# A change to a kernel

A Trainium2 kernel in raw Bass. Each change is traced through the code before it is run; then its result is given, and at the end why.

## The inputs

From the reference program:

~~~python
D_MODEL = 1024
BATCH = 1
SEQ = 256
DEPTH = 2
CHUNK = 64
Q_BLOCK = 128
EPS = 1e-6
A_HEADS = 4
A_QK_DIM = 32
A_V_DIM = 64
B_HEADS = 6
B_DIM = 64
CONV_WIDTH = 4
C_HEADS = 6
C_Q_LORA = 192
C_KV_LORA = 128
C_NOPE = 64
C_ROPE = 32
C_V_DIM = 64
ROPE_THETA = 10000.0
D_MIX = A_HEADS * A_V_DIM + B_HEADS * B_DIM + C_HEADS * C_V_DIM
IN_SIZES = (A_HEADS * A_QK_DIM, A_HEADS * A_QK_DIM, A_HEADS * A_QK_DIM, A_HEADS * A_QK_DIM, A_HEADS * A_V_DIM,
            B_HEADS * B_DIM, B_HEADS * B_DIM, B_HEADS * B_DIM, B_HEADS * B_DIM, B_HEADS, B_HEADS,
            C_Q_LORA, C_KV_LORA, C_ROPE)
IN_WIDTH = sum(IN_SIZES)
D_FF = 3584
N_EXPERTS = 8
TOP_K = 2
EXPERT_BLOCK = 256
kernel_name = "hybrid_hymba_diff_mlstm_mla_moe_block"
~~~

The reference program's inputs, by name, type and shape:

~~~text
x: float32 [1, 256, 1024]
c: float32 [1, 1024]
positions: int32 [1, 256]
w_ada: float32 [2, 2, 1024, 3072]
b_ada: float32 [2, 2, 3072]
g_norm: float32 [2, 4, 1024]
w_in: float32 [2, 1024, 2668]
w_out: float32 [2, 1024, 1024]
lam_q1: float32 [2, 32]
lam_k1: float32 [2, 32]
lam_q2: float32 [2, 32]
lam_k2: float32 [2, 32]
g_diff: float32 [2, 64]
w_conv: float32 [2, 4, 768]
b_conv: float32 [2, 768]
b_igate: float32 [2, 6]
b_fgate: float32 [2, 6]
g_mlstm: float32 [2, 384]
g_q_lat: float32 [2, 192]
g_kv_lat: float32 [2, 128]
w_uq: float32 [2, 192, 576]
w_ukv: float32 [2, 128, 768]
w_gate_d: float32 [1, 1024, 3584]
w_up_d: float32 [1, 1024, 3584]
w_down_d: float32 [1, 3584, 1024]
w_router: float32 [1, 1024, 8]
b_router: float32 [1, 8]
w_gate_e: float32 [1, 8, 1024, 3584]
w_up_e: float32 [1, 8, 1024, 3584]
w_down_e: float32 [1, 8, 3584, 1024]
~~~

## The kernel

This version passes the check below. Parts that the changes do not touch are left out, as marked.

~~~python
from contextlib import ExitStack
import numpy as np
import concourse.bass as bass
from concourse import mybir
F32 = mybir.dt.float32
I32 = mybir.dt.int32
U32 = mybir.dt.uint32
ALU = mybir.AluOpType
ACT = mybir.ActivationFunctionType
AX = mybir.AxisListType
P = 128
T, D, L = 256, 1024, 2
TB = T // P
KD = D // P
CHUNK, EPS = 64, 1e-6
AH, AQ, AV = 4, 32, 64
BH, BD, CW = 6, 64, 4
# ... lines 18 to 20 left out
COL_Q, COL_VA, COL_QK, COL_VB, COL_OB, COL_LAT = 0, 512, 768, 1536, 1920, 2304
IN_W = 2668
# ... lines 23 to 34 stand in the diff
PI_2 = float(np.float32(np.floor((TWO_PI - PI_1) * 2 ** 22) / 2 ** 22))
PI_3 = float(np.float32(TWO_PI - PI_1 - PI_2))
PI_LOW = 3.1415925
def const_table():
# ... lines 39 to 49 left out
    f = (10000.0 ** (-np.arange(0, CR, 2) / CR)).astype(np.float32)
    t[CN:CN + CR, C_FREQ] = np.concatenate([f, f])
# ... lines 52 to 75 stand in the diff
SC_LAYER = ([("a", u) for u in range(8)] + [("rot", i) for i in range(4)] + [("c", u) for u in range(6)]
            + [(k, h) for h in range(BH) for k in ("w", "s")])
TR_LAYER = (["lx", "lz", "lf", "at0", "at1", "at2", "at3", "ao"] + [f"pt{u}" for u in range(6)]
            + ["gt", "co0", "co1", "bo0", "bo1", "ada", "mt0", "mt1", "mt2", "mt3"])
class Ring:
# ... lines 81 to 84 left out
    def bank(self, name):
        return self.at[name] % self.n
    def full(self, name):
# ... lines 88 to 101 stand in the diff
    names = []
    for l in range(L):
        names += [("pre", 2 * l), ("c", l), ("a", l), ("b", l), ("post", 2 * l), ("pre", 2 * l + 1), ("post", 2 * l + 1)]
    return names
def build(nc, ap, out):
    uses = weight_uses()
    n_before = len(uses)
    slot_of = [u % SLOTS for u in range(n_before + USES)]
    assert USES % SLOTS == 0
    use_at = {u: i for i, u in enumerate(uses)}
# ... lines 112 to 117 stand in the diff
            return ctx.enter_context(nc.sbuf_tensor(name, shape, dt))
        def ps(name, shape):
            return ctx.enter_context(nc.psum_tensor(name, shape, F32))
        def sem(name):
            return ctx.enter_context(nc.semaphore(name))
        Y = ps("Y", [P, 4, 512])
        PG = ps("PG", [P, 2, 512])
        TRB = ps("TRB", [P, 2, 512])
        pj = [Y[:, 0, :], Y[:, 1, :]]
        sc = [Y[:, 2, :], Y[:, 3, :], PG[:, 0, :], PG[:, 1, :]]
        tr = [TRB[:, 0, :], TRB[:, 1, :]]
        Yf = Y[:, :, :].rearrange("p b c -> p (b c)")
        Yk = Yf.rearrange("p (k t) -> p k t", k=KD)
        ring = sb("ring", [P, SLOTS, KD, SW])
        xT = sb("xT", [P, KD, T])
        hT = sb("hT", [P, KD, T])
        scr = sb("scr", [P, KD, T])
        tok = sb("tok", [P, TB, D])
# ... lines 136 to 144 stand in the diff
        lam_in = sb("lam_in", [AQ, 4, L])
        lam_pr = sb("lam_pr", [AQ, 2, L])
        lam_e = sb("lam_e", [P, 2, L])
        lam_v = sb("lam_v", [P, L, 2])
        gq = sb("gq", [P, L, 2])
        gdr = sb("gdr", [P, L])
        gd = sb("gd", [P, L])
# ... lines 152 to 161 stand in the diff
        posi = sb("posi", [P, T], I32)
        ss = sb("ss", [P, 4])
        red = sb("red", [P, 12])
# ... lines 165 to 171 left out
        arena = sb("arena", [P, ARENA])
        cnt = sb("cnt", [P, NE], I32)
        ix8 = sb("ix8", [P, TB, NE], U32)
        top = {"mixer": 0, "ffn": 0}
        def cut(user, *dims):
            n = int(np.prod(dims))
            a = arena[:, top[user]:top[user] + n]
            top[user] += n
            return shaped(a, *dims)
        def shaped(a, *dims):
            if len(dims) == 2:
                a = a.rearrange("p (a b) -> p a b", a=dims[0])
            if len(dims) == 3:
                a = a.rearrange("p (a b c) -> p a b c", a=dims[0], b=dims[1])
            return a
        wuq = cut("mixer", 2, CH * (CN + CR))
# ... lines 188 to 193 stand in the diff
        ckT = cut("mixer", T)
        zT = cut("mixer", T)
        qall = cut("mixer", CH, T)
        kall = cut("mixer", CH, T)
        vc = cut("mixer", TB, CH * CV)
        E = cut("mixer", 4, 2 * T)
        aA = cut("mixer", 2, 3 * P)
        aT = cut("mixer", AH, 3 * P)
        conv_at = top["mixer"]
# ... lines 203 to 212 stand in the diff
        hb = shaped(E.rearrange("p a b -> p (a b)")[:, 0:TB * BH * BD], TB * BH, BD)
        scrf = scr[:, :, :].rearrange("p k t -> p (k t)")
        qks = scr[:, 0:6, :]
        kro = scr[:, 6, :]
# ... lines 217 to 234 left out
        ident = con[:, C_ID:C_ID + P]
# ... lines 236 to 238 left out
        gn = pcol[:, 0, 0:64].rearrange("p (l s k) -> p l s k", l=L, s=4)
        wc = pcol[:, 0, 64:112].rearrange("p (l j i) -> p l j i", l=L, j=CW)
        bc = pcol[:, 0, 112:124].rearrange("p (l i) -> p l i", l=L)
        bada = pcol[:, 1, 0:96].rearrange("p (n k) -> p n k", n=2 * L)
        craw = pcol[:, 1, 96:104]
# ... lines 244 to 265 left out
        param_in = sem("param_in")
# ... lines 267 to 273 stand in the diff
        pj_free = [sem(f"pj_free{i}") for i in range(2)]
        sc_full = sem("sc_full")
        sc_free = [sem(f"sc_free{i}") for i in range(4)]
        tr_full = sem("tr_full")
        tr_free = [sem(f"tr_free{i}") for i in range(2)]
        y_full = sem("y_full")
        y_quarter = sem("y_quarter")
# ... lines 281 to 287 stand in the diff
        x_upd = sem("x_upd")
        ccol_ready = sem("ccol_ready")
# ... lines 290 to 313 left out
        gu_full = sem("gu_full")
        silu_done = sem("silu_done")
        act_ready = sem("act_ready")
        down_done = sem("down_done")
# ... lines 318 to 330 left out
        def use_wait(eng, u):
            eng.wait_ge(landed[slot_of[u]], 16 * (u // SLOTS + 1))
        def per_bank(n):
            return 4 if n <= P else 2
        def ye(n, k):
# ... lines 336 to 351 stand in the diff
                i_ = Y[:, h, 0:4 * n].rearrange("p (k t) -> p k t", k=4)
# ... lines 353 to 366 left out
        def tr_done(*name):
            name = name if len(name) > 1 else name[0]
            return tr_free[TR.bank(name)], TR.before(name) + 1
# ... lines 370 to 374 left out
        def _(sp):
            w_in, w_out = ap["w_in"], ap["w_out"]
            def cols(w, c, n):
                return w[:, c:c + n].rearrange("(k p) c -> p k c", p=P)
            def rows(w, s):
# ... lines 380 to 388 stand in the diff
                    return (y_full, 2 + a) if b == D // SW - 1 else (out_read, (D // SW - 1) * a + b + 1)
                return (down_done if kind == "down" else gu_full), 2 * b + 2
            for u, (kind, a, b) in enumerate(uses):
                if u >= SLOTS:
                    sp.wait_ge(*last_reader(*uses[u - SLOTS]))
# ... lines 394 to 408 left out
                sp.dma_start(slot, src).then_inc(landed[slot_of[u]], 16)
# ... lines 410 to 413 left out
            with sp.Fori(0, NE) as e:
                for i in range(USES):
                    s, kind = i // 3, i % 3
# ... lines 417 to 425 left out
                    sp.dma_start(slot, src).then_inc(landed[slot_of[n_before + i]], 16)
# ... lines 427 to 430 left out
        def _(pe):
            mm = nc.tensor.matmul
# ... lines 433 to 442 left out
            def take_tr(name):
                b = TR.bank(name)
                if TR.before(name):
                    pe.wait_ge(tr_free[b], TR.before(name))
                return tr[b]
            def stats(which, n, q):
                bank = take_tr((which, n))
# ... lines 450 to 475 stand in the diff
                for m in range(2):
                    for k in range(KD):
                        last = mm(bank[:, m * T:m * T + n], ring[:, slots[m], k, half * P:(half + 1) * P],
                                  rhs[:, k, 0:n], start=(k == 0), stop=(k == KD - 1))
                return last
            def down_tile(n, slot, half, tile, view):
                w = ring[:, slot, :, :].rearrange("p k c -> p (k c)").rearrange("p (f c) -> p f c", f=2)
                q = per_bank(n)
                for k in range(KD):
                    last = mm(view(k), w[:, half, k * P:(k + 1) * P], act[:, tile % 2, 0:n],
                              start=(tile == 0 and k % q == 0), stop=(tile == FT - 1), skip_group_check=True)
                return last
            def mixer(l):
                def slot(name, c):
                    u = use_at[(name, l, c)]
                    use_wait(pe, u)
# ... lines 492 to 662 left out
                for h in range(BH):
# ... lines 664 to 668 left out
                    mm(bank[:, T:T + P], ident, caus, start=False, stop=True,
                       skip_group_check=True).then_inc(sc_full, 1)
# ... lines 671 to 675 left out
                pe.wait_ge(*tr_done("pt4", l))
                pe.wait_ge(*tr_done("pt5", l))
                pe.wait_ge(*pj_done("uv0", l))
                pe.wait_ge(*pj_done("uv1", l))
                for b in range(TB):
# ... lines 681 to 686 left out
                    last.then_inc(tr_full, 1)
# ... lines 688 to 691 left out
                for b in range(TB):
                    bank = take_tr((f"bo{b}", l))
                    for h in range(BH):
                        o = bank[:, h * (BD + 1):(h + 1) * (BD + 1)]
                        for kb in range(b + 1):
# ... lines 697 to 703 stand in the diff
                        pe.wait_ge(tok_ready, l + 1)
# ... lines 705 to 709 left out
                    last.then_inc(tr_full, 1)
                pe.wait_ge(*tr_done("mt2", l))
                pe.wait_ge(*tr_done("mt3", l))
# ... lines 713 to 716 left out
                for c in range(D // SW):
                    s = slot("out", c)
                    for j in range(2):
                        for k in range(KD):
                            last = mm(Yk[:, 2 * c + j, :], ring[:, s, k, j * P:(j + 1) * P], mixT[:, k, :],
# ... lines 722 to 728 stand in the diff
            bank = take_tr("lam")
            pe.wait_ge(lam_prod, 2)
            mm(bank[:, 0:2 * L], ones[0:AQ, :], lam_pr[:, :, :].rearrange("p a l -> p (a l)"),
               start=True, stop=True).then_inc(tr_full, 1)
            pe.wait_ge(x_in, 16)
            for k in range(KD):
# ... lines 735 to 761 stand in the diff
            stats("pst", 2, 5)
            stats("st", 3, 6)
            pe.wait_ge(h_ready, 4 * KD)
            bank = take_tr("router")
# ... lines 766 to 769 left out
            last.then_inc(tr_full, 1)
# ... lines 771 to 781 left out
            mm(bank[:, 2 * NE:3 * NE], ones[:, :], Mm[:, 1, :], start=False, stop=True).then_inc(tr_full, 1)
            pe.wait_ge(htok_ready, 4)
            for b in range(2):
                pe.wait_ge(tr_free[b], tr_before_experts[b])
            for b in range(2):
                pe.sem_inc(ax_free[b], AX_F)
            with pe.Fori(0, NE) as e:
                n_tok = pe.value_load(cnt[0:1, bass.ds(e, 1)], min_val=0, max_val=T)
                def expert(n):
# ... lines 791 to 812 left out
                    for t in range(FT + 1):
                        if t < FT:
                            s, half = t // 2, t % 2
                            us = [n_before + 3 * s + m for m in range(2)]
# ... lines 817 to 821 left out
                        if t >= 1:
                            s, half = (t - 1) // 2, (t - 1) % 2
# ... lines 824 to 860 left out
        def _(act_e):
            ae = act_e
            def run(out_, in_, func, **kw):
                return nc.scalar.activation(out_, in_, func, **kw)
# ... lines 865 to 868 left out
            def squares_pre(n):
                for j in range(4):
# ... lines 871 to 874 left out
                    run(scr[:, 2 * j:2 * j + 2, :], xT[:, 2 * j:2 * j + 2, :], ACT.Square).then_inc(sq_ready, 1)
            def shift(n):
                for k in range(KD):
                    ae.wait_ge(hx_ready, KD * n + k + 1)
                    run(hT[:, k, :], hT[:, k, :], ACT.Identity, bias=mod[:, n, k:k + 1]).then_inc(h_ready, 1)
            def squares_post(n, ready, value):
                ae.wait_ge(ready, value)
# ... lines 882 to 889 stand in the diff
                    return pj[PJ.bank((name, l))], pj_free[PJ.bank((name, l))]
                def tr_item(name):
                    ae.wait_ge(tr_full, TR.full((name, l)))
                    return tr[TR.bank((name, l))], tr_free[TR.bank((name, l))]
                def exps(kind, u):
# ... lines 895 to 900 left out
                    if kind == "c" and u >= 4:
                        ae.wait_ge(tr_full, TR.full((f"pt{u - 4}", l)))
# ... lines 903 to 908 left out
                for b in range(TB):
# ... lines 910 to 913 left out
                    run(sqj[:, o + CQL:o + CQL + CKV], bank[:, 12 + CQL:12 + CQL + CKV], ACT.Square,
                        scale=CKV ** -0.5, accum_out=ss[:, 2 + b:3 + b]).then_inc(free, 1)
                bank, free = pj_item("a0")
                run(qkA[:, 0:2, :], bank.rearrange("p (a t) -> p a t", a=2), ACT.Copy, scale=SC_A).then_inc(free, 1)
# ... lines 918 to 956 left out
                ae.wait_ge(tr_full, TR.full(("ao", l)))
                run(sqj[:, 0:2 * T], bank, ACT.Square).then_inc(ao_sq, 1)
                def pt(u):
# ... lines 960 to 962 left out
                    run(PT[:, p, o:o + n], bank[:, 0:n], ACT.Copy).then_inc(free, 1)
# ... lines 964 to 971 left out
                ae.wait_ge(*tr_done("gt", l))
                for h in range(BH):
                    name = (("w", h), l)
                    bank = sc[SC.bank(name)]
                    ae.wait_ge(sc_full, SC.full(name))
# ... lines 977 to 980 left out
                        bias=aK[:, BH + h:BH + h + 1]).then_inc(sc_free[SC.bank(name)], 1)
# ... lines 982 to 987 stand in the diff
                run(mixT[:, 6:8, :], bank.rearrange("p (a t) -> p a t", a=2), ACT.Copy).then_inc(free, 1)
            with nc.allow_non_contiguous_dma(reason="a few hundred single parameters, once"):
                for dst, src in params:
                    ae.dma_start(dst, src).then_inc(param_in, 16)
# ... lines 992 to 998 stand in the diff
            ae.wait_ge(tr_full, TR.full("lam"))
            run(lam_e[:, :, :], tr[TR.bank("lam")][:, 0:2 * L].rearrange("p (a l) -> p a l", a=2),
                ACT.Exp).then_inc(tr_free[TR.bank("lam")], 1)
# ... lines 1002 to 1007 stand in the diff
            squares_post(0, y_full, 2)
            squares_pre(1)
            shift(1)
            for t in range(FT):
                ae.wait_ge(gu_full, t + 1)
# ... lines 1013 to 1018 stand in the diff
            shift(2)
            mixer(1)
# ... lines 1021 to 1024 left out
            for q in range(4):
                run(tok[:, q // 2, (q % 2) * 512:(q % 2 + 1) * 512], Y[:, q, :], ACT.Copy).then_inc(htok_ready, 1)
            ae.wait_ge(gap_ready, 1)
            run(gt2[:, :, 1], gt2[:, :, 0], ACT.Exp).then_inc(gap_exp, 1)
            ae.wait_ge(*tr_done("rank"))
            ae.wait_ge(yacc_zero, 2)
            with ae.Fori(0, NE) as e:
                n_tok = ae.value_load(cnt[0:1, bass.ds(e, 1)], min_val=0, max_val=T)
                def expert(n):
# ... lines 1034 to 1036 left out
                    for i in (0, 2):
                        bank = item(i)
                        run(mixT[:, 2 * i:2 * i + 2, 0:n], bank.rearrange("p (a t) -> p a t", a=2)[:, :, 0:n],
                            ACT.Copy).then_inc(ax_free[0], 1)
# ... lines 1041 to 1044 left out
                    for t in range(FT):
                        ae.wait_ge(gu_full, e * FT + (FT + t + 1))
                        ae.wait_ge(act_ready, e * FT + (FT + t - 1))
                        run(sg[:, t % 2, 0:n], PG[:, t % 2, 0:n], ACT.Silu).then_inc(silu_done, 1)
                    ae.wait_ge(down_done, e * FT + 2 * FT)
# ... lines 1050 to 1061 left out
            for q in range(4):
                run(tok[:, q // 2, (q % 2) * 512:(q % 2 + 1) * 512], Y[:, q, :], ACT.Copy).then_inc(out_ready, 1)
        @block.vector
        def _(ve):
            V = nc.vector
            steps = [0]
            def mark(ins):
                ins.then_inc(dve_seq, 1)
                steps[0] += 1
                return ins
            def settle():
                ve.wait_ge(dve_seq, steps[0])
            def tr_item(*name):
                name = name if len(name) > 1 else name[0]
                ve.wait_ge(tr_full, TR.full(name))
# ... lines 1077 to 1115 stand in the diff
                    return pj[PJ.bank((name, l))], pj_free[PJ.bank((name, l))]
                def negmaxes(kind, *units):
                    for u in units:
                        name = ((kind, u), l)
                        i, keys = (u if kind == "a" else 8 + u), (u % 2 + 1) * P
                        ve.wait_ge(sc_full, SC.full(name))
                        bank = sc[SC.bank(name)].rearrange("p (a t) -> p a t", a=2)
                        V.tensor_reduce(nm[:, i, :], bank[:, :, 0:keys], AX.X, ALU.max, negate=True).then_inc(negmax, 1)
                def combine(h):
                    for b in range(TB):
                        ve.wait_ge(*sc_done("a", 2 * h + b, l))
                    if h >= 2:
                        ve.wait_ge(tr_full, TR.full((f"at{h - 2}", l)))
# ... lines 1129 to 1143 left out
                mark(V.memset(raw[:, :, 0:CW - 1], 0.0))
                mark(V.memset(vbx[:, :, :, BD:BD + 1].rearrange("p b h o -> p (b h) o"), 1.0))
# ... lines 1146 to 1152 stand in the diff
                V.tensor_copy(va, bank.rearrange("p (a t) -> p a t", a=2)).then_inc(free, 1)
                r = root(("c", l))
# ... lines 1155 to 1166 left out
                V.tensor_scalar(g_i[0:BH, :], bank[0:BH, T:2 * T], bg[:, l, 0:1], None, ALU.add).then_inc(free, 1)
                bank, free = tr_item("lf", l)
                V.tensor_scalar(g_f[0:BH, :], bank[0:BH, 0:T], bg[:, l, 1:2], None, ALU.add).then_inc(free, 1)
                ve.wait_ge(*tr_done("lf", l))
# ... lines 1171 to 1182 left out
                G = slice(0, BH)
# ... lines 1184 to 1200 left out
                for i in range(4):
                    name = (("rot", i), l)
                    ve.wait_ge(sc_full, SC.full(name))
# ... lines 1204 to 1209 left out
                    V.tensor_tensor(dst, bank, qcos[R, 2 * i:2 * i + nh, :], ALU.add).then_inc(sc_free[SC.bank(name)], 1)
# ... lines 1211 to 1227 left out
                for b in range(TB):
                    bank, free = pj_item(f"vb{b}")
                    V.tensor_copy(vbx[:, b, :, 0:BD], bank[:, 0:BH * BD].rearrange("p (h d) -> p h d", h=BH)).then_inc(free, 1)
# ... lines 1231 to 1237 stand in the diff
                V.tensor_tensor(tok[:, :, 0:AH * AV].rearrange("p b (h d) -> p b h d", h=AH),
                                bank.rearrange("p (b h d) -> p b h d", b=TB, h=AH), r, ALU.mult).then_inc(free, 1)
# ... lines 1240 to 1249 left out
                for h in range(BH):
                    name = (("s", h), l)
                    ve.wait_ge(sc_full, SC.full(name))
# ... lines 1253 to 1271 left out
                ve.wait_ge(*tr_done("gt", l))
# ... lines 1273 to 1278 left out
                for b, (bank, free) in enumerate(bo):
                    r = rden[:, b * BH:(b + 1) * BH].rearrange("p (h o) -> p h o", o=1).to_broadcast([P, BH, BD])
                    V.tensor_tensor(hb[:, b * BH:(b + 1) * BH, :], bank[:, :, 0:BD], r, ALU.mult).then_inc(free, 1)
# ... lines 1282 to 1292 stand in the diff
                    last = V.scalar_tensor_tensor(mixT[:, 2 + j, :], bank[:, j * T:(j + 1) * T], gml[:, l, j:j + 1],
                                                  obt[:, j, :], ALU.mult, ALU.mult)
# ... lines 1295 to 1333 left out
            ve.wait_ge(*tr_done("lam"))
            for l in range(L):
                mark(V.tensor_tensor(lam_v[:, l, 1:2], lam_e[:, 1, l:l + 1], lam_e[:, 0, l:l + 1], ALU.subtract))
            settle()
# ... lines 1338 to 1344 stand in the diff
            post(0)
            ve.wait_ge(x_upd, KD)
            pre(1)
            for t in range(FT):
                ve.wait_ge(silu_done, t + 1)
# ... lines 1350 to 1356 stand in the diff
            mixer(1)
            post(2)
# ... lines 1359 to 1361 left out
            V.tensor_tensor(lg, bank[:, 0:TB * NE].rearrange("p (b e) -> p b e", b=TB),
                            rbias[:, :].rearrange("p (o e) -> p o e", o=1).to_broadcast([P, TB, NE]), ALU.add).then_inc(free, 1)
            ve.wait_ge(*tr_done("router"))
# ... lines 1365 to 1396 left out
            with ve.Fori(0, NE) as e:
# ... lines 1398 to 1406 left out
                def expert(n):
# ... lines 1408 to 1418 left out
                    for t in range(FT):
                        ve.wait_ge(silu_done, e * FT + (FT + t + 1))
                        ve.wait_ge(down_done, e * FT + (FT + t - 1))
                        V.tensor_tensor(act[:, t % 2, 0:n], PG[:, t % 2, T:T + n], sg[:, t % 2, 0:n],
                                        ALU.mult).then_inc(act_ready, 1)
                    ve.wait_ge(down_done, e * FT + 2 * FT)
# ... lines 1425 to 1431 left out
                    for i in range(10, 14):
                        bank = item(i)
                        o = yacc[:, 2 * (i - 10):2 * (i - 10) + 2, :]
                        V.tensor_tensor(o, o, bank.rearrange("p (a t) -> p a t", a=2), ALU.add).then_inc(ax_free[i % 2], 1)
# ... lines 1436 to 1438 left out
            ve.sem_inc(yacc_ready, 4 * NE)
            post(3)
        @block.gpsimd
# ... lines 1442 to 1451 stand in the diff
                    G.tensor_tensor(xT[:, k, :], xT[:, k, :], scr[:, k, :], ALU.add).then_inc(x_upd, 1)
            def mixer(l):
                for b in range(TB):
                    po.wait_ge(*pj_done(f"lat{b}", l))
                G.tensor_copy(latn[:, :, 320:352], lat[:, :, LATW - CR:LATW]).then_inc(kr_ready, 1)
                po.wait_ge(mean_ready, 3 * l + 1)
                po.wait_ge(kr_ready, l + 1)
# ... lines 1459 to 1461 left out
                po.wait_ge(*pj_done("uq1", l))
                po.wait_ge(*pj_done("uq2", l))
                po.wait_ge(rope_set, 2)
                po.wait_ge(rstd_ready, RS[("c", l)] + 1)
                G.tensor_tensor(qcos[R, 0:CH, :], qall[R, :, :], cs.to_broadcast([CR, CH, T]), ALU.mult).then_inc(qcos_ready, 1)
                G.tensor_tensor(qcos[R, CH, :], zT[R, :], cos[R, :], ALU.mult).then_inc(qcos_ready, 1)
                po.wait_ge(*sc_done("rot", 3, l))
                po.wait_ge(qcos_ready, 2 * (l + 1))
                G.tensor_copy(kall[R, :, :], kro[R, :].rearrange("p (o t) -> p o t", o=1).to_broadcast([CR, CH, T])).then_inc(rope_done, 1)
                po.wait_ge(obt_tanh, l + 1)
                po.wait_ge(rope_done, l + 1)
                G.tensor_scalar(obt, obt, 1.0, 0.5, ALU.add, ALU.mult).then_inc(obt_ready, 1)
                po.wait_ge(mean_ready, 3 * l + 2)
                roots(("a", l), 8)
                po.wait_ge(mean_ready, 3 * l + 3)
# ... lines 1477 to 1483 stand in the diff
                norm_roots("post", 2 * l)
                update(2 * l)
                norm_roots("pre", 2 * l + 1)
                if l == 1:
                    G.memset(yacc, 0.0).then_inc(yacc_zero, 1)
                    G.memset(yeT, 0.0).then_inc(yacc_zero, 1)
# ... lines 1490 to 1507 left out
~~~

## The check

Each version is built for the chip and then run in the instruction-level simulator with its race detector on. The run must end, and the outputs must be finite and agree with the reference within bounds. A version can fail by a data race, a semaphore race, a deadlock, NaN or inf, wrong values, a read of memory that it has not written, or a refusal by the build. The simulator fills memory that was never written with NaN and refuses most reads of bytes that still belong to an earlier tile. The race detector takes semaphore waits and drains, with what follows from them, as order. Queue order serves between TensorE's matmuls and transposes, except in the row-tile case below; on another engine it does not order a compute instruction's write after an earlier compute instruction's read, whatever the distance. It also counts as data races, when nothing orders them, two engines on one PSUM bank and 32-partition quadrant, reads included; two matmuls from different row tiles of one tiling mode into one bank and quadrant; and two Pool instructions in which different Q7 cores both read or both write the same 16 partitions, the cores being counted from each operand's start partition. A wait on an engine's compute instruction covers its earlier compute instructions. Most reads of SBUF or PSUM bytes last written under another tensor's name are refused, padding included.

## Change 1, to the kernel above

~~~diff
--- before.py
+++ after.py
@@ -23,12 +23,12 @@
 LATW = IN_W - COL_LAT
 LAM0 = [0.8 - 0.6 * float(np.exp(-0.3 * l)) for l in range(L)]
 SC_A, SC_B, SC_C = AQ ** -0.5, BD ** -0.5, (CN + CR) ** -0.5
-ARENA = 24800
+ARENA = 24096
 SLOTS, SW = 7, 256
 FT = FF // P
 STAGES = FT // 2
 USES = 3 * STAGES
-NVAR = (64, 128, 192, 256)
+NVAR = (128, 192, 256)
 C_ID, C_TRI, C_CAUS, C_MU, C_MK, C_IOTA, C_ROT, C_FREQ, C_END = 0, 128, 256, 384, 512, 640, 896, 928, 929
 TWO_PI = 2.0 * np.pi
 PI_1 = 6.28125
@@ -52,24 +52,28 @@
     return t
 def weight_uses():
     uses = []
-    def ada(n):
-        uses.extend(("ada", n, c) for c in range(3 * D // SW))
+    def ada(batch):
+        uses.extend(("ada", n, 4 * g + c) for n, g in batch for c in range(4))
     def mixer(l):
         for c, w in W_IN_ORDER:
             uses.append(("in", l, (c, w)))
-        ada(2 * l + 1)
+        ada(ADA_MIXER[l])
         uses.extend(("out", l, c) for c in range(D // SW))
-    ada(0)
+    ada(ADA_START)
     mixer(0)
     for s in range(STAGES):
-        uses.extend((kind, 0, s) for kind in ("gate", "up", "down"))
-    ada(2)
+        uses.extend([("gate", 0, s), ("up", 0, s)])
+        if s % 2:
+            ada([ADA_DENSE[s // 2]])
+        uses.append(("down", 0, s))
     mixer(1)
     return uses
 W_IN_ORDER = [(COL_LAT, 256), (COL_LAT + 256, LATW - 256), (COL_Q, 256), (COL_Q + 256, 256), (COL_VA, 256),
               (COL_QK, 256), (COL_QK + 256, 256), (COL_QK + 512, 256), (COL_OB, 256), (COL_OB + 256, 128),
               (COL_VB, 256), (COL_VB + 256, 128)]
-N_ADA = 3 * D // SW
+ADA_START = [(0, 0), (0, 1)]
+ADA_MIXER = [[(0, 2), (1, 0), (1, 1)], []]
+ADA_DENSE = [(1, 2)] + [(n, g) for n in (2, 3) for g in range(3)]
 IN_ITEM = dict(zip(W_IN_ORDER, ["lat1", "lat1", "a0", "a1", "va", "qk0", "qk1", "qk2", "ob0", "ob1", "vb1", "vb1"]))
 PJ_LAYER = ["lat0", "lat1", "a0", "a1", "va", "qk0", "uq0", "uq1", "uq2", "uk0", "uk1", "uk2", "uv0", "uv1",
             "qk1", "qk2", "ob0", "ob1", "vb0", "vb1"]
@@ -88,14 +92,26 @@
         return self.at[name] + 1
     def before(self, name):
         return self.at[name] // self.n
+ROW_SLOT = {x: i % 2 for i, x in enumerate(ADA_START + ADA_MIXER[0] + ADA_DENSE + ADA_MIXER[1])}
+def ada_steps(n):
+    steps = [(0, j) for j in range(min(n, 2))]
+    for j in range(n):
+        steps.append((1, j))
+        if j + 2 < n:
+            steps.append((0, j + 2))
+    return steps
 def tr_names():
-    names = ["param1", "param2", "lam", ("ada", 0)]
+    def ada(batch):
+        return [(("ada", "adat")[i], *batch[j]) for i, j in ada_steps(len(batch))]
+    names = ["param1", "param2", "lam"] + ada(ADA_START)
     for l in range(L):
         names += [("st", 2 * l), ("r", 2 * l)]
-        names += [(("ada", 2 * l + 1) if x == "ada" else (x, l)) for x in TR_LAYER]
+        for x in TR_LAYER:
+            names += ada(ADA_MIXER[l]) if x == "ada" else [(x, l)]
         names += [("pst", 2 * l), ("pr", 2 * l), ("st", 2 * l + 1), ("r", 2 * l + 1)]
         if l == 0:
-            names += [("ada", 2), ("pst", 1), ("pr", 1)]
+            names += sum((ada([x]) for x in ADA_DENSE), [])
+            names += [("pst", 1), ("pr", 1)]
     names += ["router", "rank", ("pst", 3), ("pr", 3)]
     return names
 def rs_names():
@@ -112,6 +128,7 @@
     PJ = Ring([(x, l) for l in range(L) for x in PJ_LAYER], 2)
     SC = Ring([(x, l) for l in range(L) for x in SC_LAYER], 4)
     TR = Ring(tr_names(), 2)
+    MS = {name: i for i, name in enumerate([(kind, l) for l in range(L) for kind in "cab"])}
     RS = {name: i for i, name in enumerate(rs_names())}
     with ExitStack() as ctx:
         def sb(name, shape, dt=F32):
@@ -136,9 +153,12 @@
         mixT = sb("mixT", [P, KD, T])
         con = sb("con", [P, C_END])
         ones = sb("ones", [P, P])
-        prow = sb("prow", [P, 2, P])
         pcol = sb("pcol", [P, 2, P])
-        ccol = sb("ccol", [P, KD])
+        ccol = sb("ccol", [P, KD, 32])
+        s4 = sb("s4", [P, T])
+        arow = sb("arow", [P, 2, SW])
+        prow = arow[:, :, 0:P]
+        meps = sb("meps", [P, T])
         mod = sb("mod", [P, 2 * L, 24])
         gs = sb("gs", [P, 2 * L, KD])
         gg = sb("gg", [P, 2 * L, KD])
@@ -152,10 +172,9 @@
         bg = sb("bg", [BH, L, 2])
         rbias = sb("rbias", [P, NE])
         wr = sb("wr", [P, KD, NE])
-        ms = sb("ms", [P, len(RS), 12])
-        rs = sb("rs", [P, len(RS), 12])
-        half = sb("half", [P, 12])
-        diag = sb("diag", [P, TB, P])
+        ms = sb("ms", [P, 3 * L, 12])
+        rs = sb("rs", [P, 3 * L, 12])
+        half = sb("half", [P, T])
         rsb = sb("rsb", [P, T])
         cos = sb("cos", [P, T])
         sin = sb("sin", [P, T])
@@ -188,6 +207,7 @@
         wukv = cut("mixer", CH * (CN + CV))
         qkA = cut("mixer", 4, T)
         va = cut("mixer", TB, AH * AV)
+        lat_at = top["mixer"]
         lat = cut("mixer", TB, LATW)
         latn = cut("mixer", TB, 352)
         cqT = cut("mixer", T)
@@ -203,10 +223,10 @@
         raw = cut("mixer", 6, T + CW - 1)
         cv = cut("mixer", 6, T)
         PT = cut("mixer", CH // 2, 6 * P)
-        obt = cut("mixer", 3, T)
         vbx = cut("mixer", TB, BH, BD + 1)
         sqj = cut("mixer", 3 * T)
         g_i, g_f, g_n, g_e, g_a, g_m, g_b = (cut("mixer", T) for _ in range(7))
+        obt = shaped(arena[:, lat_at:lat_at + 3 * T], 3, T)
         qcos = shaped(PT.rearrange("p a b -> p (a b)")[:, 0:(CH + 1) * T], CH + 1, T)
         scw = shaped(arena[:, conv_at:conv_at + BH * 3 * P], BH, 3 * P)
         W = shaped(arena[:, conv_at + BH * 3 * P:conv_at + (BH + 2) * 3 * P], 2, 3 * P)
@@ -267,7 +287,6 @@
         x_in = sem("x_in")
         wl_in = sem("wl_in")
         landed = [sem(f"landed{i}") for i in range(SLOTS)]
-        ada_read = sem("ada_read")
         out_read = sem("out_read")
         const_set = sem("const_set")
         pj_full = sem("pj_full")
@@ -281,7 +300,6 @@
         sq_ready = sem("sq_ready")
         mean_ready = sem("mean_ready")
         rstd_ready = sem("rstd_ready")
-        diag_ready = sem("diag_ready")
         hx_ready = sem("hx_ready")
         h_ready = sem("h_ready")
         upd_ready = sem("upd_ready")
@@ -336,16 +354,13 @@
             q = per_bank(n)
             return Y[:, k // q, (k % q) * n:(k % q + 1) * n]
         def variants(eng, n, emit):
-            with eng.If(n > NVAR[2]):
-                emit(NVAR[3])
+            with eng.If(n > NVAR[1]):
+                emit(NVAR[2])
             with eng.Else():
-                with eng.If(n > NVAR[1]):
-                    emit(NVAR[2])
+                with eng.If(n > NVAR[0]):
+                    emit(NVAR[1])
                 with eng.Else():
-                    with eng.If(n > NVAR[0]):
-                        emit(NVAR[1])
-                    with eng.Else():
-                        emit(NVAR[0])
+                    emit(NVAR[0])
         def ye_half(copy_, n, h):
             if n <= P:
                 o = yeT[:, 4 * h:4 * h + 4, 0:n]
@@ -380,9 +395,7 @@
                 return w[s * 2 * P:(s + 1) * 2 * P, :].rearrange("(f p) c -> p f c", p=P)
             def last_reader(kind, a, b):
                 if kind == "ada":
-                    if b == N_ADA - 1:
-                        return tr_full, TR.full(("ada", a))
-                    return ada_read, (N_ADA - 1) * a + b + 1
+                    return tr_full, TR.full(("ada", a, b // 4))
                 if kind == "in":
                     return pj_full, PJ.full((IN_ITEM[b], a))
                 if kind == "out":
@@ -450,26 +463,31 @@
                 for k in range(KD):
                     if k % 2 == 0:
                         pe.wait_ge(sq_ready, 4 * q + k // 2 + 1)
-                    for b in range(TB):
-                        last = mm(bank[:, b:b + 1], scr[:, k, b * P:(b + 1) * P], ones[:, 0:1],
-                                  start=(k == 0 and b == 0), stop=(k == KD - 1), skip_group_check=True)
+                    g = 32 * (k % 4)
+                    last = mm(bank[g:g + 32, 0:T], ones[:, 0:32], scr[:, k, :], start=(k < 4), stop=(k >= 4))
                 last.then_inc(tr_full, 1)
                 bank = take_tr(({"st": "r", "pst": "pr"}[which], n))
-                pe.wait_ge(diag_ready, q + 1)
-                for b in range(TB):
-                    last = mm(bank[:, b * P:(b + 1) * P], ones[:, :], diag[:, b, :], start=True, stop=True)
+                pe.wait_ge(*tr_done(which, n))
+                mm(bank[:, 0:T], ones[:, :], s4[:, :], start=True, stop=True).then_inc(tr_full, 1)
+            def ada_rows(n, g):
+                bank = take_tr(("ada", n, g))
+                us = [use_at[("ada", n, 4 * g + c)] for c in range(4)]
+                for u in us:
+                    use_wait(pe, u)
+                for k in range(KD):
+                    for c, u in enumerate(us):
+                        last = mm(bank[32 * c:32 * c + 32, 0:SW], ccol[:, k, :], ring[:, slot_of[u], k, :],
+                                  start=(k == 0), stop=(k == KD - 1))
                 last.then_inc(tr_full, 1)
-            def ada(n):
-                bank = take_tr(("ada", n))
-                pe.wait_ge(ccol_ready, 1)
-                for c in range(N_ADA):
-                    u = use_at[("ada", n, c)]
-                    use_wait(pe, u)
-                    for j in range(2):
-                        for k in range(KD):
-                            last = mm(bank[:, 2 * c + j:2 * c + j + 1], ring[:, slot_of[u], k, j * P:(j + 1) * P],
-                                      ccol[:, k:k + 1], start=(k == 0), stop=(k == KD - 1))
-                    last.then_inc(ada_read if c < N_ADA - 1 else tr_full, 1)
+            def ada_columns(n, g):
+                bank = take_tr(("adat", n, g))
+                pe.wait_ge(*tr_done("ada", n, g))
+                for j in range(2):
+                    last = nc.tensor.transpose(bank[:, j * P:(j + 1) * P], arow[:, ROW_SLOT[n, g], j * P:(j + 1) * P], ident)
+                last.then_inc(tr_full, 1)
+            def ada(batch):
+                for i, j in ada_steps(len(batch)):
+                    (ada_rows, ada_columns)[i](*batch[j])
             def gu_tile(n, slots, half, tile, e=None):
                 bank = PG[:, tile % 2, :]
                 rhs = hT if e is None else mixT
@@ -697,7 +715,7 @@
                             c = kb * T if kb == b else P
                             last = mm(o, scw[:, h, c:c + P], vbx[:, kb, h, :], start=(kb == 0), stop=(kb == b))
                     last.then_inc(tr_full, 1)
-                ada(2 * l + 1)
+                ada(ADA_MIXER[l])
                 for i in range(4):
                     bank = take_tr((f"mt{i}", l))
                     if i == 0:
@@ -722,7 +740,7 @@
                                       start=(k == 0), stop=(k == KD - 1))
                     last.then_inc(out_read if c < D // SW - 1 else y_full, 1)
             pe.wait_ge(param_in, 16 * n_param)
-            pe.wait_ge(const_set, 2)
+            pe.wait_ge(const_set, 3)
             for i, (name, m) in enumerate((("param1", 124), ("param2", 112))):
                 bank = take_tr(name)
                 nc.tensor.transpose(bank[:, 0:m], prow[0:m, i, :], ident[0:m, 0:m]).then_inc(tr_full, 1)
@@ -735,27 +753,32 @@
                 for b in range(TB):
                     last = nc.tensor.transpose(Yk[:, k, b * P:(b + 1) * P], tok[:, b, k * P:(k + 1) * P], ident)
             last.then_inc(y_full, 1)
-            ada(0)
+            pe.wait_ge(ccol_ready, 1)
+            ada(ADA_START)
             stats("st", 0, 0)
             mixer(0)
             stats("pst", 0, 1)
             stats("st", 1, 2)
             pe.wait_ge(h_ready, 2 * KD)
-            dense = [use_at[(kind, 0, 0)] for kind in ("gate", "up", "down")]
             for t in range(FT + 1):
                 if t < FT:
                     s, half = t // 2, t % 2
-                    for kind in range(2):
-                        use_wait(pe, dense[kind] + 3 * s)
+                    us = [use_at[("gate", 0, s)], use_at[("up", 0, s)]]
+                    for u in us:
+                        use_wait(pe, u)
                     if t >= 2:
                         pe.wait_ge(act_ready, t - 1)
-                    gu_tile(T, [slot_of[dense[m] + 3 * s] for m in range(2)], half, t).then_inc(gu_full, 1)
+                    gu_tile(T, [slot_of[u] for u in us], half, t).then_inc(gu_full, 1)
+                if t % 4 == 3:
+                    ada_columns(*ADA_DENSE[t // 4])
                 if t >= 1:
                     s, half = (t - 1) // 2, (t - 1) % 2
-                    use_wait(pe, dense[2] + 3 * s)
+                    u = use_at[("down", 0, s)]
+                    use_wait(pe, u)
                     pe.wait_ge(act_ready, t)
-                    down_tile(T, slot_of[dense[2] + 3 * s], half, t - 1, lambda k: Yk[:, k, :]).then_inc(down_done, 1)
-            ada(2)
+                    down_tile(T, slot_of[u], half, t - 1, lambda k: Yk[:, k, :]).then_inc(down_done, 1)
+                if t % 4 == 2:
+                    ada_rows(*ADA_DENSE[t // 4])
             stats("pst", 1, 3)
             stats("st", 2, 4)
             mixer(1)
@@ -882,8 +905,10 @@
                 for j in range(4):
                     src = yacc[:, 2 * j:2 * j + 2, :] if n == 3 else Yk[:, 2 * j:2 * j + 2, :]
                     run(scr[:, 2 * j:2 * j + 2, :], src, ACT.Square).then_inc(sq_ready, 1)
-                ae.wait_ge(tr_full, TR.full(("pr", n)))
-                run(rsb[:, :], tr[TR.bank(("pr", n))][:, 0:T], ACT.Copy).then_inc(tr_free[TR.bank(("pr", n))], 1)
+            def ada_rows(n, g):
+                name = ("ada", n, g)
+                ae.wait_ge(tr_full, TR.full(name))
+                run(arow[:, ROW_SLOT[n, g], :], tr[TR.bank(name)][:, 0:SW], ACT.Copy).then_inc(tr_free[TR.bank(name)], 1)
             def mixer(l):
                 def pj_item(name):
                     ae.wait_ge(pj_full, PJ.full((name, l)))
@@ -982,6 +1007,8 @@
                 ae.wait_ge(*tr_done("bo0", l))
                 ae.wait_ge(*tr_done("bo1", l))
                 run(sqj[:, 0:2 * BH * BD].rearrange("p (a d) -> p a d", d=BD), hb, ACT.Square).then_inc(hb_sq, 1)
+                for n, g in ADA_MIXER[l]:
+                    ada_rows(n, g)
                 bank, free = tr_item("mt0")
                 run(mixT[:, 0:2, :], bank.rearrange("p (a t) -> p a t", a=2), ACT.Copy, scale=gd[:, l:l + 1]).then_inc(free, 1)
                 bank, free = tr_item("mt3")
@@ -992,7 +1019,8 @@
             ae.dma_start(tok[:, :, :], ap["x"][0].rearrange("(b p) d -> p b d", p=P)).then_inc(x_in, 16)
             load_latent_weights(0)
             ae.wait_ge(*tr_done("param2"))
-            run(ccol[:, :], craw, ACT.Silu).then_inc(ccol_ready, 1)
+            ae.wait_ge(const_set, 3)
+            run(ccol[:, :, 0], craw, ACT.Silu).then_inc(ccol_ready, 1)
             ae.wait_ge(rope_in, 2)
             run(sin[CN:CN + CR, :], sin[CN:CN + CR, :], ACT.Sin).then_inc(rope_set, 1)
             run(cos[CN:CN + CR, :], cos[CN:CN + CR, :], ACT.Sin).then_inc(rope_set, 1)
@@ -1002,6 +1030,8 @@
             ae.wait_ge(y_full, 1)
             for j in range(4):
                 run(xT[:, 2 * j:2 * j + 2, :], Yk[:, 2 * j:2 * j + 2, :], ACT.Copy).then_inc(y_quarter, 1)
+            for n, g in ADA_START:
+                ada_rows(n, g)
             squares_pre(0)
             shift(0)
             mixer(0)
@@ -1013,6 +1043,8 @@
                 if t >= 2:
                     ae.wait_ge(act_ready, t - 1)
                 run(sg[:, t % 2, :], PG[:, t % 2, 0:T], ACT.Silu).then_inc(silu_done, 1)
+                if t % 4 == 2:
+                    ada_rows(*ADA_DENSE[t // 4])
             squares_post(1, down_done, FT)
             load_latent_weights(1)
             squares_pre(2)
@@ -1077,39 +1109,40 @@
                 return tr[TR.bank(name)], tr_free[TR.bank(name)]
             def root(name):
                 ve.wait_ge(rstd_ready, RS[name] + 1)
-                return rs[:, RS[name], :]
-            def mean(kind, n, q):
-                bank, free = tr_item(kind, n)
-                name = ({"st": "pre", "pst": "post"}[kind], n)
-                V.tensor_scalar(ms[:, RS[name], 0:TB], bank[:, 0:TB], 1.0 / D, EPS, ALU.mult, ALU.add).then_inc(free, 1)
-                r = root(name)
-                for b in range(TB):
-                    last = V.tensor_scalar(diag[:, b, :], ident, r[:, b:b + 1], None, ALU.mult)
-                last.then_inc(diag_ready, 1)
+                return rs[:, MS[name], :]
+            def mean(kind, n):
+                sums, total, name = {"pre": ("st", "r", "pre"), "post": ("pst", "pr", "post")}[kind]
+                bank, free = tr_item(sums, n)
+                V.tensor_copy(s4[:, :], bank[:, 0:T]).then_inc(free, 1)
+                bank, free = tr_item(total, n)
+                V.tensor_scalar(meps[:, :], bank[:, 0:T], 1.0 / (32 * D), EPS, ALU.mult, ALU.add).then_inc(free, 1)
+                ve.wait_ge(rstd_ready, RS[(name, n)] + 1)
             def pre(n):
-                mean("st", n, 2 * n)
-                bank, free = tr_item("r", n)
+                mean("pre", n)
                 settle()
                 for k in range(KD):
-                    V.scalar_tensor_tensor(hT[:, k, :], xT[:, k, :], gs[:, n, k:k + 1], bank[:, 0:T],
+                    V.scalar_tensor_tensor(hT[:, k, :], xT[:, k, :], gs[:, n, k:k + 1], rsb[:, :],
                                            ALU.mult, ALU.mult).then_inc(hx_ready, 1)
-                ve.wait_ge(hx_ready, KD * (n + 1))
-                ve.sem_inc(free, 1)
             def post(n):
-                mean("pst", n, 2 * n + 1)
-                ve.wait_ge(*tr_done("pr", n))
+                mean("post", n)
                 settle()
                 for k in range(KD):
                     src = yacc[:, k, :] if n == 3 else Yk[:, k, :]
                     V.scalar_tensor_tensor(scr[:, k, :], src, gg[:, n, k:k + 1], rsb[:, :],
                                            ALU.mult, ALU.mult).then_inc(upd_ready, 1)
-            def ada(n):
-                bank, free = tr_item("ada", n)
-                V.tensor_tensor(mod[:, n, :], bank[:, 0:24], bada[:, n, :], ALU.add).then_inc(free, 1)
-                ve.wait_ge(*tr_done("ada", n))
+            def ada(n, g):
+                bank, free = tr_item("adat", n, g)
+                cols = bank[:, 0:2 * P].rearrange("p (j c x) -> p j c x", j=2, c=4)[:, :, :, 0]
+                m = slice(g * KD, (g + 1) * KD)
+                V.tensor_tensor(mod[:, n, m].rearrange("p (c j) -> p j c", j=2), cols,
+                                bada[:, n, m].rearrange("p (c j) -> p j c", j=2), ALU.add).then_inc(free, 1)
                 l, s = n // 2, 2 * (n % 2)
-                mark(V.scalar_tensor_tensor(gs[:, n, :], mod[:, n, KD:2 * KD], 1.0, gn[:, l, s, :], ALU.add, ALU.mult))
-                mark(V.tensor_tensor(gg[:, n, :], mod[:, n, 2 * KD:3 * KD], gn[:, l, s + 1, :], ALU.mult))
+                if g:
+                    ve.wait_ge(*tr_done("adat", n, g))
+                if g == 1:
+                    mark(V.scalar_tensor_tensor(gs[:, n, :], mod[:, n, m], 1.0, gn[:, l, s, :], ALU.add, ALU.mult))
+                if g == 2:
+                    mark(V.tensor_tensor(gg[:, n, :], mod[:, n, m], gn[:, l, s + 1, :], ALU.mult))
             def mixer(l):
                 def pj_item(name):
                     ve.wait_ge(pj_full, PJ.full((name, l)))
@@ -1146,7 +1179,7 @@
                 mark(V.memset(scr[:, 7, :], 0.0))
                 for b in range(TB):
                     ve.wait_ge(*pj_done(f"lat{b}", l))
-                V.tensor_scalar(ms[:, RS[("c", l)], 0:4], ss[:, :], EPS, None, ALU.add).then_inc(mean_ready, 1)
+                V.tensor_scalar(ms[:, MS[("c", l)], 0:4], ss[:, :], EPS, None, ALU.add).then_inc(mean_ready, 1)
                 bank, free = pj_item("a1")
                 V.tensor_copy(qkA[:, 2:4, :], bank.rearrange("p (a t) -> p a t", a=2)).then_inc(free, 1)
                 bank, free = pj_item("va")
@@ -1231,7 +1264,7 @@
                 ve.wait_ge(ao_sq, l + 1)
                 mark(V.tensor_reduce(red[:, 0:8], sqj[:, 0:8 * AV].rearrange("p (a d) -> p a d", d=AV), AX.X, ALU.add))
                 settle()
-                V.tensor_scalar(ms[:, RS[("a", l)], 0:8], red[:, 0:8], 1.0 / AV, EPS, ALU.mult, ALU.add).then_inc(mean_ready, 1)
+                V.tensor_scalar(ms[:, MS[("a", l)], 0:8], red[:, 0:8], 1.0 / AV, EPS, ALU.mult, ALU.add).then_inc(mean_ready, 1)
                 negmaxes("c", 4)
                 r = root(("a", l))[:, 0:8].rearrange("p (b h o) -> p b h o", b=TB, o=1).to_broadcast([P, TB, AH, AV])
                 bank, free = tr_item("ao", l)
@@ -1282,11 +1315,12 @@
                 ve.wait_ge(hb_sq, l + 1)
                 mark(V.tensor_reduce(red[:, :], sqj[:, :].rearrange("p (a d) -> p a d", d=BD), AX.X, ALU.add))
                 settle()
-                V.tensor_scalar(ms[:, RS[("b", l)], 0:12], red[:, :], 1.0 / BD, EPS, ALU.mult, ALU.add).then_inc(mean_ready, 1)
+                V.tensor_scalar(ms[:, MS[("b", l)], 0:12], red[:, :], 1.0 / BD, EPS, ALU.mult, ALU.add).then_inc(mean_ready, 1)
                 r = root(("b", l)).rearrange("p (b h o) -> p b h o", b=TB, o=1).to_broadcast([P, TB, BH, BD])
                 V.tensor_tensor(tok[:, :, AH * AV:AH * AV + BH * BD].rearrange("p b (h d) -> p b h d", h=BH),
                                 hb.rearrange("p (b h) d -> p b h d", b=TB), r, ALU.mult).then_inc(tok_ready, 1)
-                ada(2 * l + 1)
+                for n, g in ADA_MIXER[l]:
+                    ada(n, g)
                 ve.wait_ge(obt_ready, l + 1)
                 bank, free = tr_item("mt1", l)
                 for j in range(2):
@@ -1338,7 +1372,8 @@
             for l in range(L):
                 mark(V.tensor_scalar(lam_v[:, l, 1:2], lam_v[:, l, 1:2], -LAM0[l], None, ALU.add))
             ve.wait_ge(*tr_done("param2"))
-            ada(0)
+            for n, g in ADA_START:
+                ada(n, g)
             ve.wait_ge(y_quarter, 4)
             pre(0)
             mixer(0)
@@ -1350,7 +1385,8 @@
                 if t >= 2:
                     ve.wait_ge(down_done, t - 1)
                 V.tensor_tensor(act[:, t % 2, :], PG[:, t % 2, T:2 * T], sg[:, t % 2, :], ALU.mult).then_inc(act_ready, 1)
-            ada(2)
+                if t % 4 == 3:
+                    ada(*ADA_DENSE[t // 4])
             post(1)
             ve.wait_ge(x_upd, 2 * KD)
             pre(2)
@@ -1442,10 +1478,10 @@
         def _(po):
             G = nc.gpsimd
             def roots(name, n):
-                G.tensor_tensor(rs[:, RS[name], 0:n], ms[:, RS[name], 0:n], half[:, 0:n], ALU.pow).then_inc(rstd_ready, 1)
+                G.tensor_tensor(rs[:, MS[name], 0:n], ms[:, MS[name], 0:n], half[:, 0:n], ALU.pow).then_inc(rstd_ready, 1)
             def norm_roots(kind, n):
-                po.wait_ge(*tr_done({"pre": "st", "post": "pst"}[kind], n))
-                roots((kind, n), TB)
+                po.wait_ge(*tr_done({"pre": "r", "post": "pr"}[kind], n))
+                G.tensor_tensor(rsb[:, :], meps[:, :], half[:, :], ALU.pow).then_inc(rstd_ready, 1)
             def update(n):
                 for k in range(KD):
                     po.wait_ge(upd_ready, KD * n + k + 1)
@@ -1477,7 +1513,8 @@
                 roots(("b", l), 12)
             G.memset(ones[:, :], 1.0).then_inc(const_set, 1)
             G.memset(half[:, :], -0.5).then_inc(const_set, 1)
-            po.wait_ge(const_set, 2)
+            G.memset(ccol[:, :, :], 0.0).then_inc(const_set, 1)
+            po.wait_ge(const_set, 3)
             for l in range(L):
                 norm_roots("pre", 2 * l)
                 mixer(l)
~~~

### Trace

1. The hunks, in order.
 - ARENA 24800→24096; NVAR loses 64.
 - `weight_uses` and the ADA tables: modulation weights come in groups (n, g) of four uses.
 - ROW_SLOT, `ada_steps`, `tr_names`: new TRB items "ada" and "adat".
 - MS indexes ms/rs. ccol becomes [P,8,32]; s4, arow and meps are new; prow is a slice of arow; diag goes; half becomes [P,T].
 - obt now aliases lat/latn in the arena.
 - ada_read and diag_ready go; `variants` has two nested Ifs; `last_reader` for ada is tr_full.
 - PE: `stats`, `ada_rows`, `ada_columns`, dense loop. ACT: rsb copy removed, `ada_rows` added. DVE: `mean`, `pre`, `post`, `ada`. Pool: `norm_roots` over [P,T], ccol memset, const_set 3.

2. Use count. Old ada uses are 4·12 = 48. New: 8 + 12 + 28 + 0 = 48. n_before stays at 8+28+70+16 = 122, and USES = 42 is a multiple of 7. Every (n, g), n 0..3 and g 0..2, appears once: start (0,0),(0,1); mixer (0,2),(1,0),(1,1); dense (1,2) and six more.

3. Ring in the start and mixer. Four uses must be resident at once, with 7 slots. Start: u=7 waits for u=0's reader, tr_full of (0,0), issued first on PE. Mixer 0: ada uses 0..11; use 7 waits for group 0 and belongs to group 1, whose rows follow group 0's. Uses 8..11 wait for uses 1..4, groups 0 and 1; PE order is rows0, rows1, cols0, rows2. No cycle.

4. Ring in the dense part. For odd s with down_{s-1} at index i: gate i+1, up i+2, ada i+3..i+6, down i+7. down_s waits for down_{s-1}, down_done 2s, reached at t=2s. For s=3 the ada uses wait for the old ada3, down_1, gate_2 and up_2 (gu_full 6, tile 5); PE runs the rows at the end of t=6. gate_{s+1} waits for gate_s, gu_full 2s+2, at t=2s+1. Last: FT=28, rows at t=26, columns at t=27, index 6 of seven. All loads can proceed.

5. TRB order. Items: param1 0, param2 1, lam 2, ada(0,0) 3, ada(0,1) 4, adat(0,0) 5, adat(0,1) 6, st0 7. PE's `ada_steps(2)` gives the same sequence; for 3 it is rows, rows, cols, rows, cols, cols in both places. Each item is freed once: ada by ACT, adat, st, r and pr by DVE. In the dense loop at t=2: PE rows follow down tile 1 (act_ready 2); ACT copies after silu 2; PE at t=3 waits that copy before its transposes; DVE consumes them after its t=3 multiply. ACT needs tr_full, which needs only DVE's earlier multiply. In mixer 0, ACT's rows precede mt0 and DVE's three ada calls follow tok_ready; the fifth item's bank is freed by DVE's first call. No wait closes on itself.

6. Does arow get overwritten too early? Slots alternate along the global list: (0,0) 0, (0,1) 1, (0,2) 0, (1,0) 1, (1,1) 0. ACT writes (1,1) only after tr_full of rows (1,1), which PE issues after the transpose of (0,2). The Trainium skill's TensorE page says matmuls start and complete in program order, so the read is finished. prow's parameter transposes precede all of it likewise, and its bytes share arow's name.

7. ada values. `bank[32 * c:32 * c + 32, 0:SW]` with ccol[:, k, :] as 32 stationary columns: row 0 real, 31 zero. All 128 partitions are written, so ACT's copy and the transposes read nothing unwritten. The column tiles start at 0, 32, 64, 96, and groups in different quadrants of a bank are independent by the skill's PSUM page. After transpose j, column 32c holds weight column (4g+c)·256+128j+p; mod index 8g+2c+j matches `(c j)`. gs comes at g=1 and gg at g=2, after the tr_done wait on DVE's own write. g=0 is read by ACT after hx_ready, incremented by later DVE instructions.

8. ccol. Pool memsets it as the third const_set; ACT waits 3 before writing `ccol[:, :, 0]`; PE waits ccol_ready. Ordered.

9. stats. k and k+4 share a quadrant: start for k<4, stop for k≥4. Each quadrant has 32 equal rows of partial sums; s4 times ones gives 32 times the total, divided by 32·D. K is 128, so no distinct row tiles. PE waits tr_done of st before reading s4; DVE rewrites s4 only after a later st, which PE issues after that read.

10. meps and rsb. DVE writes meps and frees r; Pool waits r, writes rsb, increments rstd_ready; DVE waits RS+1, an order that Pool's calls follow. Pool's next rsb write waits for a later DVE instruction, which covers the earlier rsb reads. meps is rewritten only after DVE's rstd_ready wait. Operands are all SBUF, legal for Pool. rs/ms have 6 rows for kinds c, a, b by two layers.

11. Removed waits. ACT no longer waits pr in squares_post. `load_latent_weights(1)` still follows the down_done FT wait, after mixer 0's readers of those weights. For squares_pre(1) the guard lines are left out. DVE's removed hx_ready wait protected bank r's release; rsb needs none.

12. obt. It spans 768 words at 3456: lat (728) and 40 words of latn. Its writer consumes ob0/ob1, which in PJ order follow uv1; the uq products need cqT from latn's transposes, so PE has read latn, and latn in turn needed lat. Layer 1's lat write follows mt1's read of obt through the projection and post/pre. The exact place of the lf transposes is left out; the TR order lists lf third.

13. Space. Added: 256+256+512+256+256 = 1536 words. Removed: 256+8+256+192+12+704 = 1428. Net 108 words, 432 bytes per partition. Printed tensors come to roughly 53,000 words against 53,248 for 208 KiB; lines 165–171 and others are left out, so the total cannot be formed. The printed mixer cuts end at 22582, below 24096; ffn cuts are left out.

14. variants: above 192 runs 256, above 128 runs 192, else 128. Every n is covered.

15. Forecast: no fault follows from the printed lines. The riskiest new access is obt over lat/latn, closed by the pj_full order behind latn's transposes; the remaining doubt is the tight, unformed SBUF total. A pass is expected.

Verdict before the run: it passes the check (chance of passing: 80 in 100).

### Result

The version passed the check.

## Why change 1 passed

A near version failed with a data race:

~~~text
RaceCondition: Single-core race (core 0)
WRITE(arow) without proper synchronization with prior op READ(arow) which is PE instruction #553, but this WRITE is only synchronized with PE instructions through #552.
Prior Instruction I-1263 :  PE Matmult wait:S[tr_free0]>=15 out=[dt.float32@TRB_set:[[1024, 128], [1, 128]]] in=[dt.float32@con_set:[[929, 128], [1, 128]], dt.float32@arow_set:[[512, 128], [1, 128]]] start_tensor_calc=True stop_tensor_calc=True is_transpose=True tile_size=(128, 128) tile_position=(0, 0) 
[cut]
~~~

From that version to this one:

~~~diff
--- before.py
+++ after.py
@@ -93,4 +93,5 @@
     def before(self, name):
         return self.at[name] // self.n
+ROW_SLOT = {x: i % 2 for i, x in enumerate(ADA_START + ADA_MIXER[0] + ADA_DENSE + ADA_MIXER[1])}
 def ada_steps(n):
     steps = [(0, j) for j in range(min(n, 2))]
@@ -483,5 +484,5 @@
                 pe.wait_ge(*tr_done("ada", n, g))
                 for j in range(2):
-                    last = nc.tensor.transpose(bank[:, j * P:(j + 1) * P], arow[:, g % 2, j * P:(j + 1) * P], ident)
+                    last = nc.tensor.transpose(bank[:, j * P:(j + 1) * P], arow[:, ROW_SLOT[n, g], j * P:(j + 1) * P], ident)
                 last.then_inc(tr_full, 1)
             def ada(batch):
@@ -908,5 +909,5 @@
                 name = ("ada", n, g)
                 ae.wait_ge(tr_full, TR.full(name))
-                run(arow[:, g % 2, :], tr[TR.bank(name)][:, 0:SW], ACT.Copy).then_inc(tr_free[TR.bank(name)], 1)
+                run(arow[:, ROW_SLOT[n, g], :], tr[TR.bank(name)][:, 0:SW], ACT.Copy).then_inc(tr_free[TR.bank(name)], 1)
             def mixer(l):
                 def pj_item(name):
~~~

The easiest place to break was the reuse of `arow`, which has only two slots. In mixer 0, `ada_steps(3)` makes PE issue rows (0,2), rows (1,0), columns (0,2), rows (1,1), columns (1,0), columns (1,1).

With `g % 2`, groups (0,2) and (1,0) both take slot 0. ACT's copy of rows (1,0) waits only for `tr_full` of those rows, which PE issues just before the transposes of (0,2).

The message fits this exactly. The reader is PE #553, a transpose waiting `S[tr_free0]>=15`. Item ("ada", 0, 2) is index 28 of `tr_names`, so `tr_done` gives bank 0 and 14 + 1 = 15. The write was ordered with PE only through #552, the end of rows (1,0).

`ROW_SLOT` numbers groups along the whole list, giving (0,2) slot 0, (1,0) slot 1 and (1,1) slot 0. Each write is then two groups after the last reader of its slot, and `ada_steps` puts columns j before rows j+2. The `tr_full` wait of the later rows thus covers the transposes. The rule, from the check's statement, is that a wait on an engine's compute instruction covers its earlier compute instructions; the skill's TensorE page says matmuls complete in program order.

The trace in hindsight. The forecast was right. Step 6 decided it: it listed slots 0, 1, 0, 1, 0 and tied the write of (1,1) to the rows issued after the transpose of (0,2). 

The sums in step 13 hold: 1536 added, 1428 removed, 108 net, and the mixer cuts end at 22582. Steps 11, 12 and 13 rested on left-out lines: the guard of `squares_pre(1)`, the place of the lf transposes with obt's writer, and the full SBUF and ffn totals. The pass settles for the simulator that the build fits and that no race was reported at those places. The chip itself was not run.

To carry over. When groups (n, g) of several n share a two-slot buffer and the next group's rows are issued before the previous group's columns, run the slot index on from one n to the next: an index such as g, which restarts with each n, can give neighbours the same slot, even inside one batch, as (0,2) and (1,0) were here.
